# A change to a kernel

A Trainium2 kernel in Tile. Each change is traced through the code before it is run; then its result is given, and at the end why.

## The inputs

From the reference program:

~~~python
D_MODEL = 1024
BATCH = 1
SEQ = 1024
DEPTH = 2
GRID_W = 64
CHUNK = 128
Q_BLOCK = 128
D_A = D_MODEL // 2
H_A = 8
HD_A = D_A // H_A
D_B = D_MODEL // 2
HEAD_DIM = 64
H_B = D_B // HEAD_DIM
KV_HEADS = 2
Q_PER_KV = H_B // KV_HEADS
D_KV = KV_HEADS * HEAD_DIM
ROPE_AXIS_DIM = HEAD_DIM // 2
ROPE_THETA = 10000.0
EPS = 1e-6
SPLITS = (D_A, D_A, D_A, D_B, D_KV, D_KV, D_B)
D_IN = sum(SPLITS)
D_MIX = D_A + D_B
DEPTH_2 = 1
N_MIXERS = 4
NORM_EPS = 1e-6
GLA_HEADS = 4
GLA_DK = D_MODEL // 2
GLA_DV = D_MODEL
GLA_RANK = 16
GLA_TAU = 16.0
GLA_CHUNK = 64
GLA_IN = 2 * GLA_DK + 2 * GLA_DV + GLA_RANK
RWKV_HEAD = 64
RWKV_HEADS = D_MODEL // RWKV_HEAD
RWKV_DECAY_RANK = 64
RWKV_A_RANK = 64
RWKV_GATE_RANK = 128
RWKV_GN_EPS = 64e-5
RWKV_SHIFT_MIXES = 6
SB_HEADS = 16
SB_HEAD_DIM = D_MODEL // SB_HEADS
SB_BLOCK = 128
ML_HEADS = 4
ML_DK = D_MODEL // 2
ML_DV = D_MODEL
ML_CHUNK = 64
ML_IN = 2 * ML_DK + 2 * ML_DV + 2 * ML_HEADS
FFN_DIM = 2816
CONV_WIDTH = 3
def setup_inputs(seed=0):
    out = dict(first_inputs(seed))
    for name, value in second_inputs(seed + 1).items():
        if name != "x":
            out[name + "_2"] = value
    return out
def setup_inputs(seed=0):
    import zlib
    import numpy as np
    out = dict(_drawn_inputs(seed))
    spreads = {}
    factors = {'ln_a_b': 2.915,
     'q_norm_g': 8.0,
     'k_norm_g': 8.0,
     'l0_norm1_2': 3.939,
     'l0_gla_b_alpha_2': 3.648,
     'l0_gla_out_norm_2': 8.0,
     'l0_norm2_2': 6.1,
     'l0_ffn_conv_b_2': 6.28,
     'final_norm_2': 2.891}
    for name, (base, spread) in spreads.items():
        noise = np.random.default_rng([zlib.crc32(name.encode()), seed]).standard_normal(out[name].shape)
        drawn = base * np.exp(spread * noise) if base else spread * noise
        out[name] = jnp.asarray(drawn.astype(out[name].dtype))
    for name, factor in factors.items():
        out[name] = (out[name] * factor).astype(out[name].dtype)
    return out
~~~

## The kernel

This version passes the check below. Parts that the changes do not touch are left out, as marked.

~~~python
from contextlib import ExitStack
import numpy as np
import concourse.bass as bass
import concourse.tile as tile
from concourse import mybir
F32 = mybir.dt.float32
F32R = mybir.dt.float32r
U32 = mybir.dt.uint32
AF = mybir.ActivationFunctionType
ALU = mybir.AluOpType
AX = mybir.AxisListType
PSUM = bass.MemoryType.PSUM
DRAM = bass.MemoryType.DRAM
EPS = 1e-6
NT = 8
KT = 8
FT = 22
N_WARM = 20
ALPHA, SB = 4, 1
FG, DEC = 2, 0
HP = 10
GU, PU, YU, LAG = 2, 1, 7, 3
HO = 50
TB, TM = 16, 2
NU = (1, 2, 3)
TG = ["tr", "tr", "o", "tr", "tr", "o"]
MAP = {0: (0, 1), 2: (0,), 4: (1,), 6: (0,), 8: (1,)}
MIDS = (4,)
OWN = (90,)
W5 = (87, 88, 91, 92, 93)
def build(tc, a):
    nc = tc.nc
    seq = [0]
    def T(pool, shape, tag, dt=F32, bufs=None):
        seq[0] += 1
        return pool.tile(shape, dt, tag=tag, name=f"{tag}_{seq[0]}", bufs=bufs)
    def opened(stack, name, side="left"):
        return stack.enter_context(tc.tile_pool(name=name, bufs=1, side=side, reuse_waits="tile"))
    def opened_psum(stack, name):
        return stack.enter_context(tc.tile_pool(name=name, bufs=1, space=PSUM, reuse_waits="tile"))
    def tt(out, in0, in1, op, eng=None):
        (eng or nc.vector).tensor_tensor(out=out, in0=in0, in1=in1, op=op)
    def stt(out, in0, scalar, in1, op0, op1):
        nc.vector.scalar_tensor_tensor(out=out, in0=in0, scalar=scalar, in1=in1, op0=op0, op1=op1)
    def mm(out, lhsT, rhs, start, stop):
        nc.tensor.matmul(out, lhsT, rhs, start=start, stop=stop)
    def act(out, in_, func, **kw):
        nc.scalar.activation(out=out, in_=in_, func=func, **kw)
    def load(out, in_):
        nc.sync.dma_start(out=out, in_=in_)
    def split(hi, lo, src, on_act=False):
        if on_act:
            nc.scalar.copy(hi, src)
        else:
            nc.vector.tensor_copy(hi, src)
        tt(lo, src, hi, ALU.subtract)
    top = ExitStack()
    top.enter_context(tc.manual_schedule(engines={mybir.EngineType.PE}))
    cst = opened(top, "cst")
    dram = top.enter_context(tc.tile_pool(name="dram", bufs=1, space=DRAM))
    ident = T(cst, [128, 128], "ident")
    load(ident, a["cst"][:, 0:128])
    identr = T(cst, [128, 128], "identr", F32R)
    nc.vector.tensor_copy(identr, ident)
    nhalf = T(cst, [128, 8], "nhalf")
    nc.vector.memset(nhalf, -0.5)
    def rstd_of(ss, n=1):
        v = T(cst, [128, n], f"ve{n}", bufs=4)
        nc.vector.tensor_scalar(out=v, in0=ss, scalar1=EPS, scalar2=None, op0=ALU.add)
        r = T(cst, [128, n], f"rs{n}", bufs=4)
        tt(r, v, nhalf[:, 0:n], ALU.pow, nc.gpsimd)
        return r
    def bcast(p, src, n, tag, bufs=1):
        t = T(p, [128, n], tag, bufs=bufs)
        load(t, src.broadcast_to([128, n]))
        return t
    xpool = opened(top, "xpool")
    def big(i, dt=F32R):
        return T(xpool, [128, 8192], f"X{i}", dt)
    def hT_half(i):
        return big(i).rearrange("p (s k t) -> p s k t", s=2, k=KT)
    class Weights:
        def __init__(self, names, p, p5, n5):
            self.p, self.p5, self.n5 = p, p5, n5
            self.chunks = [a[m][i] for m in names for i in range(a[m].shape[0])]
            self.done = []
            self.at = 0
        def get(self, n=1, ahead=4, on_act=False):
            i, self.at = self.at, self.at + n
            self.fill(ahead, on_act)
            return self.done[i:i + n]
        def fill(self, ahead, on_act=False):
            while len(self.done) < min(self.at + ahead, len(self.chunks)):
                i = len(self.done)
                if i in OWN:
                    raw = T(self.own, [128, 1024], "raw2")
                else:
                    raw = T(self.p, [128, 1024], "raw", bufs=2)
                load(raw, self.chunks[i])
                if i < 62 and (i - 62) % 8 > 2 or i in W5:
                    w = T(self.p5, [128, 2, 1024], "w5", F32R, bufs=5)
                else:
                    w = T(self.p, [128, 2, 1024], "w", F32R, bufs=3)
                split(w[:, 0], w[:, 1], raw, on_act)
                self.done.append(w)
    def to_T(src, dst, c0, ps_pool, n, k0=0, tag="tr"):
        for j in range(0, n, 4):
            ps = T(ps_pool, [128, 4, 128], tag, bufs=2 if tag == "tr" else 1)
            for k in range(4):
                nc.tensor.transpose(ps[:, k], src[:, (j + k) * 128:(j + k + 1) * 128], ident)
            split(dst[:, 0, k0 + j:k0 + j + 4, c0:c0 + 128],
                  dst[:, 1, k0 + j:k0 + j + 4, c0:c0 + 128], ps, on_act=True)
    def norm_scale(xt, xn, g, junk=None):
        ss = T(cst, [128, 1], "ss", bufs=4)
        act(xn if junk is None else junk, xt, AF.Square, scale=1.0 / 32, accum_out=ss)
        r = rstd_of(ss)
        stt(xn, xt, r, g, ALU.mult, ALU.mult)
    def steps3(ps, L, R, ks, first, last):
        for k in ks:
            mm(ps, L(k, 0), R(k, 0), k == first, False)
            mm(ps, L(k, 0), R(k, 1), False, False)
            mm(ps, L(k, 1), R(k, 0), False, k == last)
    def mm3(ps, L, R, n):
        steps3(ps, L, R, range(n), 0, n - 1)
    def stat(hT, t):
        h, c = hT[t // 4], (t % 4) * 128
        return lambda k, s: h[:, s, k, c:c + 128]
    def wcols(ws, ncol):
        per = 1024 // ncol
        v = [w.rearrange("p s (k c) -> p s k c", c=ncol) for w in ws]
        return lambda k, s: v[k // per][:, s, k % per, :]
    def tok(src, t):
        return src[t * 128:(t + 1) * 128, :]
    class Norms:
        def __init__(self, src, g, tile=None, ps_pool=None, ahead=2):
            self.src, self.g, self.tile, self.ps, self.ahead = src, g, tile, ps_pool, ahead
            self.raw, self.ready, self.at, self.hT = [], [], 0, []
        def fetch(self, xt=None):
            xt = self.tile("xt") if xt is None else xt
            load(xt, tok(self.src, len(self.raw)))
            self.raw.append(xt)
        def start(self, xn=None, junk=None):
            t = len(self.ready)
            if t < NT:
                if t == len(self.raw):
                    self.fetch()
                xn = self.tile("xn") if xn is None else xn
                norm_scale(self.raw[t], xn, self.g, junk)
                self.ready.append(xn)
        def turn(self, j, tag="tr"):
            if self.at % 4 == 0 and j == 0:
                self.hT.append(hT_half(self.at // 4))
            t = self.at
            to_T(self.ready[t][:, 512 * j:], self.hT[t // 4], (t % 4) * 128, self.ps, 4, 4 * j, tag)
            self.at += j
        def next(self):
            if self.at == NT:
                return
            while len(self.ready) < min(NT, self.at + self.ahead):
                self.start()
            self.turn(0)
            self.turn(1)
            self.start()
    x_cur = a["x"]
    sW = ExitStack()
    pW = opened(top, "pW")
    W = Weights(["w_in0", "w_out0", "w_in1", "w_out1", "gla_w_in", "gla_w_out", "w_up", "w_down"],
                pW, opened(sW, "pW5"), 94)
    g_pre = T(cst, [128, 1024], "gpre")
    norms = Norms(x_cur, g_pre)
    for l in range(2):
        sP = ExitStack()
        psL = opened_psum(sP, f"psA{l}")
        def tr(dt=F32):
            return T(psL, [128, 4, 128], "tr", dt, bufs=2)
        x_new = T(dram, [1024, 1024], f"x{l}")
        q_d = T(dram, [1024, 512], f"q{l}")
        y_d = T(dram, [1024, 512], f"y{l}")
        gb_d = T(dram, [512, 1024], f"gb{l}")
        sE = ExitStack()
        pE = opened(sE, f"pE{l}", "right")
        vn = [T(pE, [128, NT, 512], f"vn{s}", F32R) for s in range(2)]
        sN = ExitStack()
        pN = opened(sN, f"pN{l}", "right")
        norms.tile, norms.ps = lambda tag: T(pN, [128, 1024], tag, bufs=2), psL
        if l == 0:
            norms.fetch()
            load(g_pre, a["pre_g"][0:1, :].broadcast_to([128, 1024]))
            warm = tr()
            for _ in range(N_WARM):
                mm(warm[:, 0], ident, ident, True, True)
            norms.start()
            ws = W.get(4, 0, True)
            norms.start()
            norms.next()
        else:
            norms.start()
            norms.start()
            ws = W.get(4)
        hT = norms.hT
        lng = bcast(pE, a["ln_a_g"][l:l + 1, :], 512, "lng")
        lnb = bcast(pE, a["ln_a_b"][l:l + 1, :], 512, "lnb")
        sb = T(pE, [128, 8], "sb")
        load(sb, a["sb"][l])
        def token_block(ws, ncol, use, after=None, mid=None):
            for t in range(NT):
                ps = T(psL, [128, 512], "mm", bufs=6)[:, 0:ncol]
                for ks in (range(0, 4), range(4, KT)):
                    steps3(ps, stat(hT, t), wcols(ws, ncol), ks, 0, KT - 1)
                    if mid is not None and ks[0] == 0:
                        mid(t)
                use(t, ps)
                if after is not None:
                    after(t)
        def use_v(t, ps):
            st = T(pE, [128, 6], "bn", bufs=2)
            nc.vector.bn_stats(out=st, in_=ps)
            mv = T(pE, [128, 2], "mv", bufs=2)
            nc.vector.bn_aggr(out=mv, in_=st)
            r = rstd_of(mv[:, 1:2])
            v1 = T(pE, [128, 512], "t1", bufs=4)
            stt(v1, ps, mv[:, 0:1], lng, ALU.subtract, ALU.mult)
            stt(v1, v1, r, lnb, ALU.mult, ALU.add)
            split(vn[0][:, t], vn[1][:, t], v1, on_act=True)
# ... lines 225 to 230 left out
        def spatial(h):
            ps = T(psL, [128, 512], "mm", bufs=6)
            mm3(ps, lambda k, s: wsT[:, s, h * 128:h * 128 + 128],
                lambda k, s: vn[s][:, :, h * 64:h * 64 + 64], 1)
            act(yA[:, :, h * 64:h * 64 + 64], ps.rearrange("p (c d) -> p c d", d=64),
                AF.Identity, bias=sb[:, h:h + 1])
        late = []
        def use_g(t, ps):
            th = T(pE, [128, 512], "t1", bufs=4)
            act(th, ps, AF.Tanh, scale=0.5)
            stt(th, th, 1.0, ps, ALU.add, ALU.mult)
            late.append((t, th))
            if t >= 2:
                while late:
                    i, x = late.pop(0)
                    stt(yA[:, i], x, 0.5, yA[:, i], ALU.mult, ALU.mult)
        def after_g(t):
            if t == 1:
                for h in range(8):
                    spatial(h)
        token_block(W.get(4), 512, use_g, after_g)
        def use_u(t, ps):
            tt(yA[:, t], ps, yA[:, t], ALU.mult)
            load(tok(y_d, t), yA[:, t])
# ... lines 255 to 260 left out
        V = T(pR, [128, NT, 2, 192], "V", F32R)
# ... lines 262 to 299 left out
        def turn_k(t):
            kd = kds.pop(t)
            pk = tr(F32R)[:, 0:2]
            for s in range(2):
                nc.tensor.transpose(pk[:, s], kd[:, s], identr)
            for v in range(2):
                for e in range(2):
                    nc.scalar.copy(Kst[64 * e:64 * e + 64, :, v, t * 128:t * 128 + 128], pk[64 * v:64 * v + 64])
        token_block(W.get(2), 256, use_kv, lambda t: turn_k(t - 3) if t >= 3 else None)
        qTs, qss = {}, {}
        def use_q(t, ps):
            qr = T(pT, [128, 512], "t1", bufs=2)
            rope(qr, T(pT, [128, 512], "sq", bufs=2), T(pT, [128, 512], "qn", bufs=2), ps, 8, 0, t)
            if t == 0:
                qss[0] = T(pT, [128, 8, 2, 64], "qs", F32R)
                split_q(0, qr)
            else:
                load(tok(q_d, t), qr)
        def split_q(qt, q):
            split(qss[qt][:, :, 0], qss[qt][:, :, 1], q.rearrange("p (h d) -> p h d", d=64))
        def prep_turn(g):
            qt, kv = divmod(g, 2)
            qT = qTs[g] = T(pR, [128, 4, 128], "qT", F32R, bufs=2)
            pq = tr(F32R)
            for k in range(4):
                nc.tensor.transpose(pq[:, k], qss[qt][:, 4 * kv + k].rearrange("p s d -> p (s d)"), identr)
            nc.scalar.copy(qT, pq)
        token_block(W.get(4), 512, use_q, lambda t: kds and turn_k(min(kds)))
        ws = W.get(4)
        def gate_b(u, ps, th):
            hf, j = 1 - u // 4, u % 4
            for k in range(0, KT, 2):
                steps3(ps, wcols(ws[j:j + 1], 128), lambda k, s: hT[hf][:, s, k, :], range(k, k + 2), 0, KT - 1)
                if k < KT - 2:
                    yield
            act(th, ps, AF.Tanh, scale=0.5)
            stt(th, th, 1.0, ps, ALU.add, ALU.mult)
            load(gb_d[j * 128:(j + 1) * 128, hf * 512:hf * 512 + 512], th)
            yield
        for u in range(6):
            for _ in gate_b(u, T(psL, [128, 512], "mm", bufs=6), T(pT, [128, 512], "t1", bufs=2)):
                pass
            if u in (1, 2):
                prep_turn(u - 1)
        sT_.close()
        sP.close()
        sB = ExitStack()
        psL = opened_psum(sB, f"psB{l}")
        pB = opened(sB, f"pB{l}", "right")
        pQ = opened(sB, f"pQ{l}", "right")
        g_post = bcast(cst, a["post_g"][l:l + 1, :], 1024, "gpost")
        g_pre = bcast(cst, a["pre_g"][1:2, :] if l == 0 else a["norm1"], 1024, "gpre")
        XB = big(1, F32).rearrange("p (u k) -> p u k", u=8)
        qf, ya = XB[:, 7, 0:512], XB[:, 7, 512:1024]
        count = [0, 0]
        Ps, gbs, pos, yTs = {}, {}, {}, {}
        def prep_load(qt):
            gbs[qt] = T(pB, [128, 4, 128], "gb", bufs=2)
            for j in (0, 2):
                load(gbs[qt][:, j:j + 2], gb_d[128 * j:128 * j + 256, qt * 128:qt * 128 + 128]
                     .rearrange("(j p) t -> p j t", p=128))
            if qt:
                load(qf, tok(q_d, qt))
                qss[qt] = T(pQ, [128, 8, 2, 64], "qs", F32R)
                split_q(qt, qf)
        def scores(g):
            qt, kv = divmod(g, 2)
            sm = T(pQ, [128, 4], "sm", bufs=3)
            P = {}
            for hh in (0, 2, 1, 3):
                ps = T(psL, [128, 1024], "S", bufs=2)
                for c in range(2):
                    for s in range(2):
                        mm(ps[:, 512 * c:512 * c + 512], qTs[g][:, hh],
                           Kst[:, s, kv, 512 * c:512 * c + 512], s == 0, s == 1)
                    if c == 0:
                        yield
                nm = T(pQ, [128, 1], "nm", bufs=4)
                nc.vector.reduce_max(out=nm, in_=ps, axis=AX.X, negate=True)
                P[hh] = XB[:, count[1] % 7]
                count[1] += 1
                act(P[hh], ps, AF.Exp, bias=nm, accum_out=sm[:, hh:hh + 1])
                if hh == 3:
                    ri = T(pQ, [128, 4], "ri", bufs=3)
                    nc.vector.reciprocal(ri, sm)
                    rb = T(pQ, [128, 4, 64], "rb")
                    nc.vector.tensor_copy(rb, ri.unsqueeze(2).broadcast_to([128, 4, 64]))
                    Ps[g] = P, rb
                yield
        def turn(g, u):
            qt, kv = divmod(g, 2)
            P, rb = Ps[g]
            pr, k2 = divmod(u, 4)
            third = 8 * g + u < TB and (8 * g + u) % TM == TM - 1
            ptr = T(psL, [128, 4, 128], "o" if third else "tr", bufs=1 if third else 2)
            ptr = ptr.rearrange("p (k e) t -> p k e t", k=2)
            for k in range(2):
                for e in range(2):
                    kt = 2 * k2 + k
                    nc.tensor.transpose(ptr[:, k, e], P[pr + 2 * e][:, kt * 128:kt * 128 + 128], ident)
            PT = XA[:, count[0] % 8]
            count[0] += 1
            split(PT[:, 0], PT[:, 1], ptr, on_act=True)
            return PT
        def gate(g):
            qt, kv = divmod(g, 2)
            rb = Ps[g][1]
            pr_ = tr()[:, 0:2]
            for j in range(2):
                nc.tensor.transpose(pr_[:, j], rb[:, 2 * j:2 * j + 2].rearrange("p h d -> p (h d)"), ident)
            gr = gbs[qt][:, 2 * kv:2 * kv + 2]
            stt(gr, gr, 0.5, pr_, ALU.mult, ALU.mult)
        def attend(g, u, PT):
            qt, kv = divmod(g, 2)
            pr, k2 = divmod(u, 4)
            if k2 == 0:
                pos[pr] = T(psL, [128, 512], "po", bufs=1)[:, 0:256]
            po = pos[pr]
            for k in range(2):
                kt = 2 * k2 + k
                for s in range(2):
                    mm(po, V[:, kt, kv, pr * 64:pr * 64 + 128], PT[:, s, k].rearrange("p h t -> p (h t)"),
                       kt == 0 and s == 0, kt == 7 and s == 1)
            if k2 == 3:
                mine, other = slice(64 * pr, 64 * pr + 64), slice(64 - 64 * pr, 128 - 64 * pr)
                ol = T(pB, [128, 256], "ol")
                with tc.high_priority(HO):
                    nc.scalar.copy(ol[mine], po[other])
                    tt(ol[mine], po[mine], ol[mine], ALU.add)
                gr = gbs[qt][mine, 2 * kv:2 * kv + 2]
                tt(gr, ol[mine].rearrange("p (j t) -> p j t", j=2), gr, ALU.mult)
                if kv == 1 and pr == 1:
                    yb = yTs[qt, 1] = T(pB, [128, 2, 4, 128], "yb", F32R)
                    split(yb[:, 0], yb[:, 1], gbs.pop(qt), on_act=True)
        def turn_ya(qt):
            load(ya, tok(y_d, qt))
            yTs[qt, 0] = T(pB, [128, 2, 4, 128], "ya", F32R)
            to_T(ya, yTs[qt, 0], 0, psL, 4)
        def project(qt):
            xt = T(pB, [128, 1024], "xt")
            load(xt, tok(x_cur, qt))
            tmp = T(pB, [128, 1024], "tmp")
            ss = T(cst, [128, 2], "ss2", bufs=2)
            for c in range(2):
                ps = T(psL, [128, 512], "o", bufs=1) if qt < NT - 2 + (c == 0) else T(psL, [128, 1024], "S", bufs=2)[:, 0:512]
                for k in range(KT):
                    steps3(ps, lambda k, s: yTs[qt, k // 4][:, s, k % 4, :], wcols(wo[4 * c:4 * c + 4], 512),
                           [k], 0, KT - 1)
                    if k < KT - 1:
                        yield
                sl = slice(512 * c, 512 * c + 512)
                act(tmp[:, sl], ps, AF.Square, scale=1.0 / 32, accum_out=ss[:, c:c + 1])
                tt(tmp[:, sl], ps, g_post[:, sl], ALU.mult)
                if c == 1:
                    s = T(cst, [128, 1], "ss", bufs=4)
                    tt(s, ss[:, 0:1], ss[:, 1:2], ALU.add)
                    r = rstd_of(s)
                    stt(xt, tmp, r, xt, ALU.mult, ALU.add)
                    load(tok(x_new, qt), xt)
                yield
        wo = W.get(8, 0)
        units = [gate_b(6, T(psL, [128, 512], "o", bufs=1), T(pB, [128, 1024], "xt")[:, 0:512]),
                 gate_b(7, T(psL, [128, 512], "po", bufs=1), T(pB, [128, 1024], "tmp")[:, 0:512])]
        for i, _ in enumerate(scores(0)):
            next(units[i // 4])
        XA = big(0).rearrange("p (u s k h t) -> p u s k h t", u=8, s=2, k=2, h=2)
        prep_load(0)
        norms = Norms(x_new, g_pre, ps_pool=psL)
        lag, queue, stepped = [], [], [None]
        def step(*ks):
            if queue and stepped[0] != (g, u) and queue[0][1] % 8 in ks:
                next(queue[0][0])
                stepped[0] = g, u
                queue[0][1] += 1
                if queue[0][1] == 16:
                    queue.pop(0)
        for g in range(2 * NT):
            qt, kv = divmod(g, 2)
            nxt = scores(g + 1) if g + 1 < 2 * NT else iter(())
            if kv == 0 and qt + 1 < NT:
# ... lines 480 to 482 left out
            for u in range(8):
                if kv == 0 and u == 2 and qt > 0:
                    queue.append([project(qt - 1), 0])
                PT = turn(g, u)
                next(nxt, None)
                if u == GU:
                    gate(g)
                if u == PU and g + 2 < 2 * NT:
                    prep_turn(g + 2)
                step(1, 2, 3, 4, 5, 6, 7)
                if kv == 1 and u == YU:
                    turn_ya(qt)
                lag.append((g, u, PT))
                if len(lag) > LAG:
                    attend(*lag.pop(0))
                step(0)
                if g == 2 * NT - 1 and u in NU:
                    i = NU.index(u) + 1
                    norms.fetch(XB[:, i])
                    norms.start(XB[:, i], XB[:, 3 if i < 3 else 4])
        queue.append([project(NT - 1), 0])
        while lag:
            attend(*lag.pop(0))
        tags = iter(TG)
        for p, n in queue:
            for i in range(n, 16):
                if p is queue[-1][0]:
                    for j in MAP.get(i, ()):
                        norms.turn(j, next(tags))
                next(p)
        sB.close()
# ... lines 514 to 519 left out
    W.own = pY
# ... lines 521 to 534 left out
    was = T(pG, [128, 8, 128], "kk", F32R)
    def f4(dt=F32):
        return T(pG4, [128, NT, 128], "f4", dt, bufs=5)
    def pair():
        return T(W.p5, [128, 2, 1024], "w5", F32R, bufs=5)
    def f3(ps, L, R, start=True, stop=True):
        mm(ps, L[0], R[0], start, False)
        mm(ps, L[0], R[1], False, False)
        mm(ps, L[1], R[0], False, stop)
    norms.tile, norms.ps = lambda tag: f4().rearrange("p t i -> p (t i)"), psG
    norms.start()
    norms.start()
    on = bcast(cst, a["gla_out_norm"], 1024, "gpost")
    def gmm(n=512, tag="mm"):
        return T(psG, [128, 512], tag, bufs=2)[:, 0:n]
    def split_alpha():
        wal = f4()
        load(wal, a["w_alpha_down"])
        nc.vector.tensor_copy(was, wal)
        w4, r4 = (x.rearrange("p k (b u i) -> p k b u i", u=2, i=16) for x in (was, wal))
        tt(w4[:, :, :, 1], r4[:, :, :, 1], w4[:, :, :, 0], ALU.subtract)
        wu = f4().rearrange("p t i -> p (t i)")[:, 0:512]
        load(wu, a["w_alpha_up"])
        nc.vector.tensor_copy(wup, wu)
        nc.vector.tensor_scalar(out=wu, in0=wu, scalar1=cols[:, 0:1], scalar2=None, op0=ALU.mult)
        stt(wup, wup, cols[:, 1:2], wu, ALU.mult, ALU.add)
    def alpha_low():
        for hf in range(2):
            ps = gmm()
            for k in range(KT):
                for s in range(2):
                    mm(ps, was[:, k], hT[hf][:, s, k, :], k == 0 and s == 0, k == KT - 1 and s == 1)
            sl = aT[:, hf * 512:hf * 512 + 512]
            act(sl, ps, AF.Identity, bias=cols[:, 2:3])
            tt(sl[64:96], ps[64:96], sl[64:96], ALU.subtract)
    ch = lambda x: x.rearrange("p t (c i) -> p t c i", c=2)
    def decays(h):
        z = T(psG, [128, NT, 128], "big")
        flat = lambda x: x.rearrange("p t i -> p (t i)")
        bl = T(pG, [128, NT, 1], "bl")
        bs, ep, en = f4(), f4(), f4()
        parts = [slice(4 * hf, 4 * hf + 4) for hf in range(2)]
        for hf, ts_ in enumerate(parts):
            mm(flat(z[:, ts_]), wup[:, h * 128:h * 128 + 128], aT[:, hf * 512:hf * 512 + 512], True, True)
        act(bs, z, AF.Abs)
        act(bs, bs, AF.Exp, scale=-1.0)
        act(bs, bs, AF.Ln, bias=1.0)
# ... lines 582 to 590 left out
        act(bl, bl, AF.Exp, scale=1.0 / 16)
# ... lines 592 to 594 left out
    def chunks(h, v, rs, kT, sT, qq, gd):
        S = Sp = None
        for t in range(NT):
# ... lines 598 to 604 left out
            if t < NT - 1:
                with tc.high_priority(HP):
# ... lines 607 to 611 left out
                    S = Sn
# ... lines 613 to 622 left out
    ws = W.get(2, 1)
    hT = norms.hT
    for h in range(4):
# ... lines 626 to 628 left out
        def of(x):
            return lambda t: [x[:, s, 128 * t:128 * t + 128] for s in range(2)]
        def v(t):
            return [vs[t // 4][:, s, t % 4] for s in range(2)]
        for t in range(NT):
# ... lines 634 to 636 left out
            for half in range(2):
                steps3(ps, stat(hT, t), wcols(ws, 256), range(4 * half, 4 * half + 4), 0, KT - 1)
                if half == 0 and (t == 6 if h == 0 else t == DEC):
                    dec = decays(h)
            split(*v(t), ps, on_act=True)
            if h == 0:
                if t:
                    norms.next()
                if t == ALPHA:
                    split_alpha()
        ep, en, gd = dec
        kk = T(pG, [128, NT, 128], "kk")
        ke = f4()
        ws = W.get(1, 2)
        for hf in range(2):
            ps = gmm().rearrange("p (t i) -> p t i", t=4)
            mm3(ps.rearrange("p t i -> p (t i)"), wcols(ws, 128), lambda k, s: hT[hf][:, s, k, :], KT)
            ts_ = slice(4 * hf, 4 * hf + 4)
            tt(kk[:, ts_], ps, en[:, ts_], ALU.mult)
            n = 4 - hf
            ts_ = slice(4 * hf, 4 * hf + n)
            tt(ke[:, ts_], kk[:, ts_], gd[:, ts_].broadcast_to([128, n, 128]), ALU.mult)
        sT = f4()
        nc.gpsimd.memset(sT, 0.0)
        sp = T(pG, [128, 2, 1024], "sp", F32R)
        sc = T(psG, [128, NT, 128], "big")
        def score(hf):
            ts_ = slice(4 * hf, 4 * hf + 4)
            for i in range(4 * hf, 4 * hf + 4):
                mm(sc[:, i], kk[:, i], qq[:, i], True, True)
            nc.vector.copy_predicated(sT[:, ts_], mask.bitcast(U32).unsqueeze(1).broadcast_to([128, 4, 128]), sc[:, ts_])
            split(halves(sp)[:, 0, ts_], halves(sp)[:, 1, ts_], sT[:, ts_], on_act=True)
        qq = T(cst, [128, 1024], "gpre").rearrange("p (t i) -> p t i", t=NT)
        qp, kp = pair(), pair()
        halves = lambda x: x.rearrange("p s (t i) -> p s t i", t=NT)
        ws = W.get(1, 2)
        for hf in range(2):
            ps = gmm().rearrange("p (t i) -> p t i", t=4)
            mm3(ps.rearrange("p t i -> p (t i)"), wcols(ws, 128), lambda k, s: hT[hf][:, s, k, :], KT)
            ts_ = slice(4 * hf, 4 * hf + 4)
            if hf == 1:
                score(0)
            stt(qq[:, ts_], ps, 128.0 ** -0.5, ep[:, ts_], ALU.mult, ALU.mult)
            split(halves(qp)[:, 0, ts_], halves(qp)[:, 1, ts_], qq[:, ts_], on_act=True)
            n = 4 - hf
            pt = T(psG, [128, 4, 128], "tr", bufs=2)[:, 0:n]
            for k in range(n):
                nc.tensor.transpose(pt[:, k], ke[:, 4 * hf + k], ident)
            ts_ = slice(4 * hf, 4 * hf + n)
            split(halves(kp)[:, 0, ts_], halves(kp)[:, 1, ts_], pt, on_act=True)
        rs = []
        run = chunks(h, v, rs, of(kp), of(sp), of(qp), gd)
        ws = W.get(2, 3 if h == 3 else 1)
        for t in range(NT):
# ... lines 691 to 700 left out
            act(r_, ps, AF.Tanh, scale=0.5)
            stt(r_, r_, 1.0, ps, ALU.add, ALU.mult)
            if t >= NT - 7 + len(MIDS) - 1:
                next(run)
            if h == 3 and t == 4:
                y0 = f4().rearrange("p t i -> p (t i)")
                load(y0, tok(y_d, 0))
            elif h == 3 and t > 5:
                to_T(y0[:, 512 * (t - 6):], yTs[0][t - 6], 0, psG, 4)
    sG.close()
    pH = opened(sH, "pH", "right")
    psH = opened_psum(sH, "psH")
    g_pre = bcast(cst, a["norm2"], 1024, "gpre")
    hT = [hT_half(0), hT_half(1)]
    wo = W.get(8, 0)
    def turn_y(t):
        y = yrs.pop(t)
        yTs[t] = [T(pH, [128, 2, 4, 128], f"yT{j}", F32R, bufs=2) for j in range(2)]
        for j in range(2):
            to_T(y[:, 512 * j:], yTs[t][j], 0, psH, 4)
            yield
    def turn_x(t):
        xn = T(pH, [128, 1024], "xn", bufs=3)
        norm_scale(xts.pop(t), xn, g_pre)
        for j in (0, 4):
            to_T(xn[:, 128 * j:], hT[t // 4], (t % 4) * 128, psH, 4, j)
            yield
    xts, yrs = {}, {}
    for t in range(NT):
        for i in range(max(t, 1), min(t + 2, NT - 1) + 1):
            if i not in yTs and i not in yrs:
                yrs[i] = T(pH, [128, 1024], "yr", bufs=2)
                nc.scalar.dma_start(out=yrs[i], in_=tok(y_d, i))
        ty = turn_y(t + 1) if t + 1 < NT else iter(())
        tx = turn_x(t - 1) if t else iter(())
        xt = xts[t] = T(pH, [128, 1024], "xt", bufs=3)
        load(xt, tok(x_cur, t))
        for c in range(2):
            ps = T(psH, [128, 512], "mm", bufs=4)
            for half in range(2):
                steps3(ps, lambda k, s: yTs[t][k // 4][:, s, k % 4, :], wcols(wo[4 * c:4 * c + 4], 512),
                       range(4 * half, 4 * half + 4), 0, KT - 1)
                for step in ((), (tx,), (ty, tx), (ty,))[2 * c + half]:
                    next(step, None)
            sl = slice(512 * c, 512 * c + 512)
            tt(xt[:, sl], xt[:, sl], ps, ALU.add)
            if t == NT - 1 and c == 0:
                W.fill(3)
        load(tok(x_new, t), xt)
    xn = T(cst, [128, 1024], "gpost")
    norm_scale(xts[NT - 1], xn, g_pre)
    sH.close()
    sW.close()
    x_cur = x_new
    sF = ExitStack()
    pF = opened(sF, "pF", "right")
    gs = T(pF, [128, FT, 1024], "gs")
    cw = T(pF, [128, 2 * FT, 3], "cw")
    load(cw, a["conv_w"])
    cb = T(pF, [128, 2 * FT], "cb")
    load(cb, a["conv_b"])
    sU = ExitStack()
    pU = opened(sU, "pU", "right")
    psU = opened_psum(sU, "psU")
    cv = {}
    def up_mm(ps, w, hf):
        mm3(ps[:, 512 * hf:512 * hf + 512], w, lambda k, s: hT[hf][:, s, k, :], KT)
    def up_use(n, ps):
        i, g = divmod(n, 2)
        j = i + FT * g
        c = cv[g] = T(pU, [128, 1024], f"c{g}")
        act(c, ps, AF.Identity, scale=cw[:, j, 2:3], bias=cb[:, j:j + 1])
        stt(c[:, 1:], ps[:, :1023], cw[:, j, 1:2], c[:, 1:], ALU.mult, ALU.add)
        stt(c[:, 2:], ps[:, :1022], cw[:, j, 0:1], c[:, 2:], ALU.mult, ALU.add)
        if g == 1:
            th = T(pU, [128, 1024], "th")
            act(th, cv[0], AF.Tanh, scale=0.5)
            stt(th, th, 1.0, cv[0], ALU.add, ALU.mult)
            stt(gs[:, i], th, 0.5, cv[1], ALU.mult, ALU.mult)
    def gsplit(n):
        gT = gX[:, n % 4]
        split(gT[:, 0], gT[:, 1], gs[:, n % FT])
        return gT
    first = [(wcols(W.get(1, 2), 128), T(psU, [128, 1024], "u", bufs=3)) for _ in range(3)]
    for hf in range(2):
        for n, (w, ps) in enumerate(first):
            up_mm(ps, w, hf)
            if hf == 0 and n == 1:
                to_T(xn, hT[1], 384, psU, KT)
            if hf == 1:
                up_use(n, ps)
    for n in range(3, 2 * FT):
        w = wcols(W.get(1, 2), 128)
        ps = T(psU, [128, 1024], "u", bufs=3)
        up_mm(ps, w, 0)
        if n == 2 * FT - 1:
            gX = big(0).rearrange("p (u s k) -> p u s k", u=4, s=2)
            gTs = [gsplit(k) for k in range(2)]
        up_mm(ps, w, 1)
        up_use(n, ps)
    sU.close()
    sD = ExitStack()
    pD = opened(sD, "pD", "right")
    psD = opened_psum(sD, "psD")
    acc = big(1, F32).rearrange("p (t c) -> p t c", t=NT)
    load(acc, x_cur.rearrange("(t p) c -> p t c", p=128))
    gf = bcast(cst, a["final_norm"], 1024, "gpre")
    n = 0
    last = 4
    order = (6, 7, 0, 1, 2, 3, 4, 5)
    ssd = T(pD, [128, 2, NT], "ssd")
    rs = {}
    def rstd_last(t):
        ss = T(cst, [128, 1], "ss", bufs=4)
        tt(ss, ssd[:, 0, t:t + 1], ssd[:, 1, t:t + 1], ALU.add)
        rs[t] = rstd_of(ss)
    def finish(t):
        act(acc[:, t, 0:512], acc[:, t, 0:512], AF.Identity, scale=rs[t])
        yield
        stt(acc[:, t, 512:], acc[:, t, 512:], rs[t], gf[:, 512:], ALU.mult, ALU.mult)
        load(tok(a["out"], t), acc[:, t])
        yield
    for c in range(2):
        ps = [T(psD, [128, 512], f"d{t}") for t in range(NT)]
        gT, ww = {}, {}
        def down(t, ks):
            steps3(ps[t], lambda k, s: gT[k][:, s, t * 128:t * 128 + 128], lambda k, s: ww[k][:, s], ks, 0, FT - 1)
# ... lines 828 to 852 left out
    for _ in finish(order[-1]):
# ... lines 854 to 858 left out
def _rope_tables():
    inv = np.float32(10000.0) ** (-np.arange(0, 32, 2, dtype=np.float32) / np.float32(32))
    s = np.arange(1024)
    row, col = (s // 64).astype(np.float32), (s % 64).astype(np.float32)
    ar, ac = row[:, None] * inv[None, :], col[:, None] * inv[None, :]
    cos = np.concatenate([np.cos(ar), np.cos(ar), np.cos(ac), np.cos(ac)], 1)
    sin = np.concatenate([-np.sin(ar), np.sin(ar), -np.sin(ac), np.sin(ac)], 1)
    t = np.stack([cos, sin]).astype(np.float32).reshape(2, 8, 128, 64)
    return np.ascontiguousarray(t.transpose(2, 0, 1, 3))
def _constants():
    i = np.arange(128)
    low = (i == 33) | (i >= 96)
    cols = np.stack([low, 1 - 2 * low, (i >= 32) & (i < 64)], 1)
    return np.concatenate([np.eye(128), i[:, None] <= i[None, :], cols], 1).astype(np.float32)
def _cols(w, n):
    k, c = w.shape[0] // 128, w.shape[1] // n
    per = 1024 // n
    return w.reshape(k // per, per, 128, c, n).transpose(3, 0, 2, 1, 4).reshape(c * (k // per), 128, 1024)
# ... lines 877 to 886 left out
        ws = f["spatial_w"][l].transpose(2, 0, 1).reshape(1, 128, 1024)
# ... lines 888 to 899 left out
    up, bias = f["l0_gla_w_alpha_up_2"], f["l0_gla_b_alpha_2"][None]
# ... lines 901 to 904 left out
    up = f["l0_ffn_w_up_2"]
# ... lines 906 to 912 left out
def kernel(**inputs):
# ... lines 914 to 917 left out
    aps = {k: nc.dram_tensor(k, v.shape, mybir.dt.from_np(v.dtype), kind="ExternalInput").ap()
           for k, v in arrays.items()}
    aps["out"] = nc.dram_tensor("out", (1024, 1024), F32, kind="ExternalOutput").ap()
# ... lines 921 to 925 left out
~~~

## The check

Each version is built for the chip and then run in the instruction-level simulator with its race detector on. The run must end, and the outputs must be finite and agree with the reference within bounds. A version can fail by a data race, a semaphore race, a deadlock, NaN or inf, wrong values, a read of memory that it has not written, or a refusal by the build. The simulator fills memory that was never written with NaN and refuses most reads of bytes that still belong to an earlier tile. Tile gives a tile its slot at its first write; tiles of one tag take their slots in the order in which the code first writes them, while other ready work may be reordered; a deadlock over slots is found when the kernel is built.

## Change 1, to the kernel above

~~~diff
--- before.py
+++ after.py
@@ -15,7 +15,7 @@
 NT = 8
 KT = 8
 FT = 22
-N_WARM = 20
+N_WARM = 10
 ALPHA, SB = 4, 1
 FG, DEC = 2, 0
 HP = 10
@@ -75,10 +75,14 @@
         load(t, src.broadcast_to([128, n]))
         return t
     xpool = opened(top, "xpool")
-    def big(i, dt=F32R):
-        return T(xpool, [128, 8192], f"X{i}", dt)
+    def quarter(i, dt=F32R):
+        return T(xpool, [128, 4096], f"X{i}", dt)
+    def hT_quarter(i):
+        return quarter(i).rearrange("p (s k t) -> p s k t", s=2, k=4)
     def hT_half(i):
-        return big(i).rearrange("p (s k t) -> p s k t", s=2, k=KT)
+        return [hT_quarter(2 * i), hT_quarter(2 * i + 1)]
+    def feat(h):
+        return lambda k, s: h[k // 4][:, s, k % 4, :]
     class Weights:
         def __init__(self, names, p, p5, n5):
             self.p, self.p5, self.n5 = p, p5, n5
@@ -124,7 +128,7 @@
         steps3(ps, L, R, range(n), 0, n - 1)
     def stat(hT, t):
         h, c = hT[t // 4], (t % 4) * 128
-        return lambda k, s: h[:, s, k, c:c + 128]
+        return lambda k, s: h[k // 4][:, s, k % 4, c:c + 128]
     def wcols(ws, ncol):
         per = 1024 // ncol
         v = [w.rearrange("p s (k c) -> p s k c", c=ncol) for w in ws]
@@ -151,7 +155,7 @@
             if self.at % 4 == 0 and j == 0:
                 self.hT.append(hT_half(self.at // 4))
             t = self.at
-            to_T(self.ready[t][:, 512 * j:], self.hT[t // 4], (t % 4) * 128, self.ps, 4, 4 * j, tag)
+            to_T(self.ready[t][:, 512 * j:], self.hT[t // 4][j], (t % 4) * 128, self.ps, 4, 0, tag)
             self.at += j
         def next(self):
             if self.at == NT:
@@ -164,7 +168,7 @@
     x_cur = a["x"]
     sW = ExitStack()
     pW = opened(top, "pW")
-    W = Weights(["w_in0", "w_out0", "w_in1", "w_out1", "gla_w_in", "gla_w_out", "w_up", "w_down"],
+    W = Weights(["w_in0", "w_out0", "w_in1", "w_out1", "gla_w_in", "gla_w_out", "w_down"],
                 pW, opened(sW, "pW5"), 94)
     g_pre = T(cst, [128, 1024], "gpre")
     norms = Norms(x_cur, g_pre)
@@ -189,6 +193,13 @@
             warm = tr()
             for _ in range(N_WARM):
                 mm(warm[:, 0], ident, ident, True, True)
+            wide = [T(psL, [128, 512], "mm", bufs=6) for _ in range(2)]
+            for _ in range(3):
+                mm(wide[0], identr, identr.unsqueeze(1).broadcast_to([128, 4, 128]), True, True)
+            for _ in range(2):
+                for e in range(2):
+                    r = identr[64 * e:64 * e + 64]
+                    mm(wide[e], r, r.unsqueeze(1).broadcast_to([64, 4, 128]), True, True)
             norms.start()
             ws = W.get(4, 0, True)
             norms.start()
@@ -329,7 +340,7 @@
         def gate_b(u, ps, th):
             hf, j = 1 - u // 4, u % 4
             for k in range(0, KT, 2):
-                steps3(ps, wcols(ws[j:j + 1], 128), lambda k, s: hT[hf][:, s, k, :], range(k, k + 2), 0, KT - 1)
+                steps3(ps, wcols(ws[j:j + 1], 128), feat(hT[hf]), range(k, k + 2), 0, KT - 1)
                 if k < KT - 2:
                     yield
             act(th, ps, AF.Tanh, scale=0.5)
@@ -349,8 +360,8 @@
         pQ = opened(sB, f"pQ{l}", "right")
         g_post = bcast(cst, a["post_g"][l:l + 1, :], 1024, "gpost")
         g_pre = bcast(cst, a["pre_g"][1:2, :] if l == 0 else a["norm1"], 1024, "gpre")
-        XB = big(1, F32).rearrange("p (u k) -> p u k", u=8)
-        qf, ya = XB[:, 7, 0:512], XB[:, 7, 512:1024]
+        XB = [x[:, j] for x in (quarter(i, F32).rearrange("p (u k) -> p u k", u=4) for i in (2, 3)) for j in range(4)]
+        qf, ya = XB[7][:, 0:512], XB[7][:, 512:1024]
         count = [0, 0]
         Ps, gbs, pos, yTs = {}, {}, {}, {}
         def prep_load(qt):
@@ -376,7 +387,7 @@
                         yield
                 nm = T(pQ, [128, 1], "nm", bufs=4)
                 nc.vector.reduce_max(out=nm, in_=ps, axis=AX.X, negate=True)
-                P[hh] = XB[:, count[1] % 7]
+                P[hh] = XB[count[1] % 7]
                 count[1] += 1
                 act(P[hh], ps, AF.Exp, bias=nm, accum_out=sm[:, hh:hh + 1])
                 if hh == 3:
@@ -397,7 +408,7 @@
                 for e in range(2):
                     kt = 2 * k2 + k
                     nc.tensor.transpose(ptr[:, k, e], P[pr + 2 * e][:, kt * 128:kt * 128 + 128], ident)
-            PT = XA[:, count[0] % 8]
+            PT = XA[count[0] % 8]
             count[0] += 1
             split(PT[:, 0], PT[:, 1], ptr, on_act=True)
             return PT
@@ -462,7 +473,8 @@
                  gate_b(7, T(psL, [128, 512], "po", bufs=1), T(pB, [128, 1024], "tmp")[:, 0:512])]
         for i, _ in enumerate(scores(0)):
             next(units[i // 4])
-        XA = big(0).rearrange("p (u s k h t) -> p u s k h t", u=8, s=2, k=2, h=2)
+        XA = [x[:, j] for x in (quarter(i).rearrange("p (u s k h t) -> p u s k h t", u=4, s=2, k=2, h=2)
+                                for i in (0, 1)) for j in range(4)]
         prep_load(0)
         norms = Norms(x_new, g_pre, ps_pool=psL)
         lag, queue, stepped = [], [], [None]
@@ -498,8 +510,8 @@
                 step(0)
                 if g == 2 * NT - 1 and u in NU:
                     i = NU.index(u) + 1
-                    norms.fetch(XB[:, i])
-                    norms.start(XB[:, i], XB[:, 3 if i < 3 else 4])
+                    norms.fetch(XB[i])
+                    norms.start(XB[i], XB[3 if i < 3 else 4])
         queue.append([project(NT - 1), 0])
         while lag:
             attend(*lag.pop(0))
@@ -563,7 +575,7 @@
             ps = gmm()
             for k in range(KT):
                 for s in range(2):
-                    mm(ps, was[:, k], hT[hf][:, s, k, :], k == 0 and s == 0, k == KT - 1 and s == 1)
+                    mm(ps, was[:, k], feat(hT[hf])(k, s), k == 0 and s == 0, k == KT - 1 and s == 1)
             sl = aT[:, hf * 512:hf * 512 + 512]
             act(sl, ps, AF.Identity, bias=cols[:, 2:3])
             tt(sl[64:96], ps[64:96], sl[64:96], ALU.subtract)
@@ -650,7 +662,7 @@
         ws = W.get(1, 2)
         for hf in range(2):
             ps = gmm().rearrange("p (t i) -> p t i", t=4)
-            mm3(ps.rearrange("p t i -> p (t i)"), wcols(ws, 128), lambda k, s: hT[hf][:, s, k, :], KT)
+            mm3(ps.rearrange("p t i -> p (t i)"), wcols(ws, 128), feat(hT[hf]), KT)
             ts_ = slice(4 * hf, 4 * hf + 4)
             tt(kk[:, ts_], ps, en[:, ts_], ALU.mult)
             n = 4 - hf
@@ -672,7 +684,7 @@
         ws = W.get(1, 2)
         for hf in range(2):
             ps = gmm().rearrange("p (t i) -> p t i", t=4)
-            mm3(ps.rearrange("p t i -> p (t i)"), wcols(ws, 128), lambda k, s: hT[hf][:, s, k, :], KT)
+            mm3(ps.rearrange("p t i -> p (t i)"), wcols(ws, 128), feat(hT[hf]), KT)
             ts_ = slice(4 * hf, 4 * hf + 4)
             if hf == 1:
                 score(0)
@@ -711,7 +723,9 @@
     pH = opened(sH, "pH", "right")
     psH = opened_psum(sH, "psH")
     g_pre = bcast(cst, a["norm2"], 1024, "gpre")
-    hT = [hT_half(0), hT_half(1)]
+    A11, A12, A22 = (hT_quarter(i) for i in range(3))
+    sums = quarter(3, F32).rearrange("p (s k t) -> p s k t", s=2, k=4)
+    S1f, S3f = sums[:, 0], sums[:, 1]
     wo = W.get(8, 0)
     def turn_y(t):
         y = yrs.pop(t)
@@ -719,12 +733,42 @@
         for j in range(2):
             to_T(y[:, 512 * j:], yTs[t][j], 0, psH, 4)
             yield
+    def four_T(src, ps_pool):
+        ps = T(ps_pool, [128, 4, 128], "tr", bufs=2)
+        for k in range(4):
+            nc.tensor.transpose(ps[:, k], src[:, k * 128:(k + 1) * 128], ident)
+        return ps
+    def quarters(t, xn, ps_pool):
+        if t < 4:
+            for j, A in enumerate((A11, A12)):
+                to_T(xn[:, 512 * j:], A, t * 128, ps_pool, 4)
+                yield
+            return
+        c = slice((t - 4) * 128, (t - 3) * 128)
+        p21 = four_T(xn, ps_pool)
+        tt(S3f[:, :, c], A11[:, 0, :, c], p21, ALU.subtract)
+        nc.scalar.copy(S1f[:, :, c], p21)
+        tt(S3f[:, :, c], S3f[:, :, c], A11[:, 1, :, c], ALU.add)
+        yield
+        p22 = four_T(xn[:, 512:], ps_pool)
+        split(A22[:, 0, :, c], A22[:, 1, :, c], p22, on_act=True)
+        tt(S1f[:, :, c], S1f[:, :, c], p22, ALU.add)
+        yield
     def turn_x(t):
         xn = T(pH, [128, 1024], "xn", bufs=3)
         norm_scale(xts.pop(t), xn, g_pre)
-        for j in (0, 4):
-            to_T(xn[:, 128 * j:], hT[t // 4], (t % 4) * 128, psH, 4, j)
-            yield
+        yield from quarters(t, xn, psH)
+    raws = {}
+    def up_load(p):
+        raws[p] = [T(pF, [128, 1024], "rawx", bufs=2) if p % 2 else T(W.p, [128, 1024], "raw", bufs=2)
+                   for _ in range(2)]
+        for i in range(2):
+            load(raws[p][i], a["w_up"][2 * p + 1 - i])
+    def w_pair(i):
+        if i in (3, 5) or i > 5 and i % 4 == 1:
+            return T(pU, [128, 2, 1024], "wx", F32R)
+        return T(W.p, [128, 2, 1024], "w", F32R, bufs=3)
+    ops = {}
     xts, yrs = {}, {}
     for t in range(NT):
         for i in range(max(t, 1), min(t + 2, NT - 1) + 1):
@@ -745,16 +789,18 @@
             sl = slice(512 * c, 512 * c + 512)
             tt(xt[:, sl], xt[:, sl], ps, ALU.add)
             if t == NT - 1 and c == 0:
-                W.fill(3)
+                up_load(0)
+                ops[0] = [w_pair(0)]
+                split(ops[0][0][:, 0], ops[0][0][:, 1], raws[0][0], on_act=True)
         load(tok(x_new, t), xt)
     xn = T(cst, [128, 1024], "gpost")
     norm_scale(xts[NT - 1], xn, g_pre)
     sH.close()
     sW.close()
     x_cur = x_new
+    g_d = T(dram, [FT * 128, 1024], "gs")
     sF = ExitStack()
     pF = opened(sF, "pF", "right")
-    gs = T(pF, [128, FT, 1024], "gs")
     cw = T(pF, [128, 2 * FT, 3], "cw")
     load(cw, a["conv_w"])
     cb = T(pF, [128, 2 * FT], "cb")
@@ -762,47 +808,166 @@
     sU = ExitStack()
     pU = opened(sU, "pU", "right")
     psU = opened_psum(sU, "psU")
-    cv = {}
-    def up_mm(ps, w, hf):
-        mm3(ps[:, 512 * hf:512 * hf + 512], w, lambda k, s: hT[hf][:, s, k, :], KT)
-    def up_use(n, ps):
-        i, g = divmod(n, 2)
-        j = i + FT * g
-        c = cv[g] = T(pU, [128, 1024], f"c{g}")
-        act(c, ps, AF.Identity, scale=cw[:, j, 2:3], bias=cb[:, j:j + 1])
-        stt(c[:, 1:], ps[:, :1023], cw[:, j, 1:2], c[:, 1:], ALU.mult, ALU.add)
-        stt(c[:, 2:], ps[:, :1022], cw[:, j, 0:1], c[:, 2:], ALU.mult, ALU.add)
-        if g == 1:
-            th = T(pU, [128, 1024], "th")
-            act(th, cv[0], AF.Tanh, scale=0.5)
-            stt(th, th, 1.0, cv[0], ALU.add, ALU.mult)
-            stt(gs[:, i], th, 0.5, cv[1], ALU.mult, ALU.mult)
+    S1, S2, S3 = (T(pU, [128, 2, 4, 512], f"S{i}", F32R) for i in range(1, 4))
+    def up_ops(p):
+        r1, r2 = raws.pop(p)
+        lo, hi = slice(0, 512), slice(512, 1024)
+        w = ops.setdefault(p, [])
+        if not w:
+            w.append(w_pair(3 * p))
+            split(w[0][:, 0], w[0][:, 1], r1, on_act=True)
+        t23 = T(pU, [128, 1024], "t23")
+        tt(t23[:, hi], r2[:, hi], r2[:, lo], ALU.subtract, nc.gpsimd)
+        tt(r2[:, lo], r2[:, lo], r1[:, lo], ALU.subtract, nc.gpsimd)
+        tt(t23[:, lo], r2[:, hi], r2[:, lo], ALU.subtract, nc.gpsimd)
+        tt(r1[:, hi], r1[:, hi], t23[:, lo], ALU.subtract, nc.gpsimd)
+        for src in (r2, t23):
+            w.append(w_pair(3 * p + len(w)))
+            split(w[-1][:, 0], w[-1][:, 1], src, on_act=True)
+        w.append(T(pU, [128, 2, 512], "w4", F32R, bufs=2))
+        split(w[3][:, 0], w[3][:, 1], r1[:, hi], on_act=True)
+    def product(ps, p, i, half, A, first, last=True):
+        w = ops[p][i]
+        c = 512 * half
+        for k in range(4):
+            L = [w[:, s, c + 128 * k:c + 128 * k + 128] for s in range(2)]
+            R = [A[:, s, k, :] for s in range(2)]
+            for n, (x, y) in enumerate(((0, 0), (0, 1), (1, 0))):
+                nc.tensor.matmul(ps, L[x], R[y], start=first and k == n == 0, stop=k == 3 and n == 2,
+                                 skip_group_check=True)
+    def bank(tag):
+        return T(psU, [128, 512], tag, bufs=3)
+    st = {}
+    t1, t2 = slice(0, 512), slice(512, 1024)
+    def add(x, ps):
+        tt(x, x, ps, ALU.add)
+    def P1(p):
+        s = st[p] = {"a": bank("a"), "up": T(pU, [128, 1024], "up", bufs=2)}
+        product(s["a"], p, 0, 0, A11, True)
+        nc.scalar.copy(s["up"][:, t1], s["a"])
+    def P2(p):
+        b = bank("b")
+        product(b, p, 0, 1, A12, True)
+        add(st[p]["up"][:, t1], b)
+    def P5(p):
+        s = st[p]
+        s["c"], s["gate"] = bank("b"), T(pU, [128, 1024], "gate", bufs=2)
+        product(s["c"], p, 1, 0, S1, True)
+        nc.scalar.copy(s["gate"][:, t2], s["c"])
+    def P6(p):
+        s = st[p]
+        product(s["a"], p, 2, 0, S2, False)
+        nc.scalar.copy(s["gate"][:, t1], s["a"])
+    def P3(p):
+        s = st[p]
+        product(s["c"], p, 1, 1, S4, False)
+        add(s["gate"][:, t1], s.pop("c"))
+    def P7(p):
+        s = st[p]
+        product(s["a"], p, 2, 1, S3, False)
+        add(s["gate"][:, t2], s["a"])
+    def P4(p):
+        s = st[p]
+        product(s["a"], p, 3, 0, A22, False)
+        nc.scalar.copy(s["up"][:, t2], s["a"])
     def gsplit(n):
-        gT = gX[:, n % 4]
-        split(gT[:, 0], gT[:, 1], gs[:, n % FT])
+        raw = T(pF, [128, 1024], "rawx", bufs=2)
+        load(raw, tok(g_d, n % FT))
+        gT = gX[n % 4]
+        split(gT[:, 0], gT[:, 1], raw, on_act=True)
         return gT
-    first = [(wcols(W.get(1, 2), 128), T(psU, [128, 1024], "u", bufs=3)) for _ in range(3)]
-    for hf in range(2):
-        for n, (w, ps) in enumerate(first):
-            up_mm(ps, w, hf)
-            if hf == 0 and n == 1:
-                to_T(xn, hT[1], 384, psU, KT)
-            if hf == 1:
-                up_use(n, ps)
-    for n in range(3, 2 * FT):
-        w = wcols(W.get(1, 2), 128)
-        ps = T(psU, [128, 1024], "u", bufs=3)
-        up_mm(ps, w, 0)
-        if n == 2 * FT - 1:
-            gX = big(0).rearrange("p (u s k) -> p u s k", u=4, s=2)
-            gTs = [gsplit(k) for k in range(2)]
-        up_mm(ps, w, 1)
-        up_use(n, ps)
+    def conv(u, j, tag):
+        c = T(cst, [128, 1024], tag)
+        act(c, u, AF.Identity, scale=cw[:, j, 2:3], bias=cb[:, j:j + 1])
+        stt(c[:, 1:], u[:, :1023], cw[:, j, 1:2], c[:, 1:], ALU.mult, ALU.add)
+        stt(c[:, 2:], u[:, :1022], cw[:, j, 0:1], c[:, 2:], ALU.mult, ALU.add)
+        return c
+    def gated(p):
+        g = conv(st[p].pop("gate"), p, "gpre")
+        th = st[p]["th"] = T(pU, [128, 1024], "th")
+        act(th, g, AF.Tanh, scale=0.5)
+        stt(th, th, 1.0, g, ALU.add, ALU.mult)
+    def stored(p):
+        s = st.pop(p)
+        c = conv(s["up"], FT + p, "gpost")
+        stt(s["th"], s["th"], 0.5, c, ALU.mult, ALU.mult)
+        load(tok(g_d, p), s["th"])
+        del ops[p]
+    up_ops(0)
+    up_load(1)
+    P1(0)
+    P2(0)
+    up_ops(1)
+    for _ in quarters(NT - 1, xn, psU):
+        pass
+    P1(1)
+    P2(1)
+    for p in range(2):
+        b = bank("b")
+        product(b, p, 3, 0, A22, True)
+        nc.scalar.copy(st[p]["up"][:, t2], b)
+    pairs = [slice(0, 2), slice(2, 4)]
+    def split_sum(S, k, f):
+        split(S[:, 0, k], S[:, 1, k], f, on_act=True)
+    for k in pairs:
+        split_sum(S1, k, S1f[:, k])
+    tmp = [x.rearrange("p (k t) -> p k t", k=2) for x in (T(cst, [128, 1024], "gpre"), T(pU, [128, 1024], "th"))]
+    for s2, k in zip(tmp, pairs):
+        tt(s2, S1f[:, k], A11[:, 0, k], ALU.subtract)
+        tt(s2, s2, A11[:, 1, k], ALU.subtract)
+        split_sum(S2, k, s2)
+    for k in pairs:
+        split_sum(S3, k, S3f[:, k])
+    S4 = hT_quarter(3)
+    for s2, k in zip(tmp, pairs):
+        tt(s2, A12[:, 0, k], s2, ALU.subtract)
+        tt(s2, s2, A12[:, 1, k], ALU.add)
+        split_sum(S4, k, s2)
+    def sum21(p):
+        add(st[p]["up"][:, t2], st[p]["a"])
+    P5(0)
+    P5(1)
+    P6(0)
+    P7(0)
+    sum21(0)
+    P3(0)
+    gated(0)
+    stored(0)
+    up_load(2)
+    P6(1)
+    P7(1)
+    sum21(1)
+    up_ops(2)
+    P3(1)
+    gated(1)
+    stored(1)
+    for p in range(2, FT):
+        if p + 1 < FT:
+            up_load(p + 1)
+        P1(p)
+        P2(p)
+        P5(p)
+        if p > 2:
+            P4(p - 1)
+            stored(p - 1)
+        P6(p)
+        if p + 1 < FT:
+            up_ops(p + 1)
+        else:
+            W.fill(2, True)
+        P3(p)
+        P7(p)
+        gated(p)
+    gX = [x[:, u] for x in (quarter(i).rearrange("p (u s k) -> p u s k", u=2, s=2) for i in (0, 1))
+          for u in range(2)]
+    gTs = [gsplit(k) for k in range(2)]
+    P4(FT - 1)
+    stored(FT - 1)
     sU.close()
     sD = ExitStack()
     pD = opened(sD, "pD", "right")
     psD = opened_psum(sD, "psD")
-    acc = big(1, F32).rearrange("p (t c) -> p t c", t=NT)
+    acc = T(pD, [128, NT, 1024], "acc")
     load(acc, x_cur.rearrange("(t p) c -> p t c", p=128))
     gf = bcast(cst, a["final_norm"], 1024, "gpre")
     n = 0
~~~

### Trace

1. Hunks in order.
 - N_WARM falls from 20 to 10. `big` becomes `quarter` (tags X0..X3, 16 KiB each), `hT_half` returns two quarters, and `feat` and `stat` index `h[k // 4][:, s, k % 4]`.
 - `Norms.turn` writes `hT[t // 4][j]` with k0 = 0.
 - `w_up` leaves the `Weights` list.
 - Warm-up gains seven F32R matmuls into two "mm" banks, four of them with K = 64.
 - XB and XA become lists of eight slices over two quarters each.
 - The up projection becomes seven block products: A11, A12, A22, float32 sums in X3, then S1..S4. New tags include "wx", "w4", "t23", "up", "gate", "rawx", "a", "b".
 - `gs` moves to DRAM as `g_d`. `gX` moves to X0 and X1, and `acc` moves to pD.

2. Quarter layout. `turn(j)` transposes features 512j to 512j+511 into quarter j, slots 0..3. `stat` for k = 5 reads `h[1][:, s, 1]`, which is feature block 5. First trip t=0 writes X0 then X1, and t=4 opens X2 and X3. This is consistent.

3. XB and XA. Index 7 is the last slice of X3, and `qf` and `ya` use it; scores use `count % 7`, so they never touch it. `scores(0)` writes XB (X2, X3) after the hf=1 gates, u = 0..3. `gate_b(6)` and `gate_b(7)` have hf=0 and read X0 and X1, and XA is first written after them. At the end of a layer MAP holds six turns, so tokens 0..2 go into new X0/X1 tiles after the last `attend`. Token 4, which opens X2/X3, comes later, after the XB rows 1..3 were transposed. Finer tiles only split the releases.

4. Warm-up. Is the 3-D moving operand against a 2-D output legal? `spatial` already passes `[128, 8, 64]` to a `[128, 512]` output, and a zero step is an ordinary access pattern of 512 columns. Could the K=64 pair collide? e=0 writes `wide[0]` and e=1 writes `wide[1]`, so the two row tiles have separate banks; the Trainium skill's PSUM page names one shared bank as the danger between row tiles. The full-array matmuls into `wide[0]` share array rows with the e=0 tile, so they are not different row tiles of one mode. `identr` is written by `tensor_copy` beforehand. Nothing reads these banks.

5. Weight indices. The constant 62 marks the chunks of two layers; gla_w_in adds 24 and gla_w_out 8, giving 94 = n5. `wo = W.get(8, 0)` leaves `at` at 94. With `w_up` gone, `W.fill(2, True)` at p=21 loads chunks 94 and 95, the first of w_down. Neither is in W5 or OWN, so the closed pW5 is not used. The old last `W.get(1, 2)` likewise left two chunks ahead.

6. Algebra. The old `divmod(n, 2)` puts gate at even chunks, so r1 = `w_up[2p+1]` = up (U1, U2) and r2 = gate (G1, G2). `up_ops` gives w1 = [G1−U1, G2], w2 = [G2−G1+U1, G2−G1], w3 = U2−(G2−G1+U1). The split of r1 reads it before its high half is overwritten, and Tile orders that.
 - Sums: S1 = A21+A22, S3 = A11−A21, S2 = S1−A11, S4 = A12−S2, each with the low parts included.
 - up[t1] = P1+P2.
 - gate[t1] = (P1+P6)+(P5+P3).
 - gate[t2] = P5+(P1+P6+P7).
 - up[t2] = P1+P6+P7+w3·A22.
 These are Winograd's four outputs with the sign of the fourth product folded into w3. For p=0 and 1, A22·w3 goes to a "b" bank first, and `sum21` adds "a" after P7. Also right.

7. PSUM. Tags a(3)+b(3)+tr(2) = 8 banks. "a" stays live from P1(p) to P4(p), and P1(p+1) precedes P4(p), so two are live. "c" sits in "b" until P3. Does P6 accumulate on P1's data? Only P1 has start=True in that bank; transposes go to "tr", so no other start clears its bits. Each product ends with stop, and the intermediate ACT and DVE reads are ordered by Tile against the next product. The skill allows a synchronised read of a partial sum.

8. Weight slots, where a deadlock could sit. "w" has 3 slots and "wx" 1.
 - p=0: i=0,1,2 take the "w" slots of chunks 86, 89, 90. Chunks 86 and 89 end with c=0 and 90 with c=1, all matmuls already issued on PE. Closed.
 - p=1: i=3 wx, i=4 w (the slot of i=0, done after P1(0), P2(0)), i=5 wx, which needs P1(1) and P2(1). Those come later on PE; do they need i=5? They read only `ops[1][0]`, and the transposes between them use two fresh "tr" slots. No cycle.
 - p=2: i=6,7,8 take slots of 1, 2 and 4. i=4 frees at P3(1), which needs nothing of p=2.
 - p=3: 9 wx, 10 w, 11 w; 11 waits for P3(2). p=4: 12 w, 13 wx, 14 w.
 - Last, p=21: 63 w, 64 w, 65 wx, and the fill takes the slots of 62 and 63.
 Every wait points to PE work that does not need the waiter.

9. Other slots. Raw pairs alternate between "raw" (even p) and "rawx" (odd p), each freed by `up_ops` two pairs earlier. "up" and "gate" have two buffers and at most two live tiles. "th" serves `tmp[1]`, then `gated(p)` up to the store in `stored(p)`, which always precedes `gated(p+1)`. "gpre" goes from g_pre, read by the last `norm_scale`, to `tmp[0]`, then conv; "gpost" from xn, read by `quarters(7)`, to conv.

10. X slots. S4 takes X3 over `sums`; its first write follows `split_sum(S3, ...)` and the S2 reads, the last reads of `sums`. gX takes X0 and X1 after P1(21) and P2(21); P4(21) uses A22 in X2. The two early `gsplit` calls read rows 0 and 1 of `g_d`, stored long before.

11. First reads. `turn_x` reaches t=6 in the last trip, with both yields consumed by the two `tx` steps; t=7 comes through psU before S1. For t=4..7 columns t−4 of A11 were written at t=0..3. Each DVE operation has at most one PSUM input, and gpsimd sees only SBUF.

12. Space in the up phase: pU 49152+8192+4096+8192+8192+8192+4096 = 90112; pF 8928; xpool 65536; pW 32768. The old phase held 90112+736 in pF and 12288 in pU with the same xpool and pW, so the new sum (99040 against 103136) is smaller. The down phase loses 88 KiB and gains about 40.

13. Weighing. No printed line produces a fault. The riskiest access is i=5 into the single "wx" slot while its forerunner is still needed, closed by P1(1) and P2(1) reading only `ops[1][0]`. Residual doubt lies in the builder's treatment of K=64 warm-ups and `skip_group_check`, and in left-out uses of `hT`. A pass is the forecast.

Verdict before the run: it passes the check (chance of passing: 85 in 100).

### Result

The version passed the check. It also gave the right result on a Trainium2 chip.

## Why change 1 passed

A near version deadlocked:

~~~text
DeadlockException: Deadlock detected!
Tile raw_2493_15225 (needed by I-15227, InstDMACopy from kernel.py::50) is waiting for a slot of tag 'raw' of pool 'pW' (bufs=2); all of that tag's slots are held by raw_2447_14907, raw_2448_14908.
Tile w_2449_14911 (needed by I-14912, InstTensorCopy from kernel.py::53) is waiting for a slot of tag 'w' of pool 'pW' (bufs=3); all of that tag's slots are held by w_2240_13712, w_2339_14193, w_2341_14198.
Tile rawx_2503_15299 (needed by I-15301, InstDMACopy from kernel.py::50) is waiting for a slot of tag 'rawx' of pool 'pF' (bufs=2); all of that tag's slots are held by rawx_2466_14992, rawx_2467_14993.
[cut]
~~~

From that version to this one:

~~~diff
--- before.py
+++ after.py
@@ -725,5 +725,6 @@
     g_pre = bcast(cst, a["norm2"], 1024, "gpre")
     A11, A12, A22 = (hT_quarter(i) for i in range(3))
-    S1f, S3f = (quarter(3, F32).rearrange("p (s k t) -> p s k t", s=2, k=4)[:, s] for s in range(2))
+    sums = quarter(3, F32).rearrange("p (s k t) -> p s k t", s=2, k=4)
+    S1f, S3f = sums[:, 0], sums[:, 1]
     wo = W.get(8, 0)
     def turn_y(t):
~~~

The risk is the fp32 sums in X3. `quarter` makes a new tile of tag X3 at each call, and xpool has one slot per tag. Here `sums` is a single tile, and `S1f, S3f = sums[:, 0], sums[:, 1]` are two views of it, so both can be written token by token.

The near version called `quarter(3, F32)` once for each name. `quarters` writes `S3f` first, so that tile takes the slot. The next line, `nc.scalar.copy(S1f[:, :, c], p21)`, needs a second slot. It is free only after `split_sum(S3, ...)`, which needs the columns of tokens 4 to 7. The stuck copy keeps p21 in one of two "tr" banks, and PE, in manual order, likely stalls at a later transpose, short of token 7.

The message fits as the tail of that stall. `w_2449_14911`, named right after `raw_2447` and `raw_2448`, is likely `w_pair(0)`. The three "w" tiles that hold its slots are likely chunks 86, 89 and 90 of `wo`, still to be read by the stalled output projection. The raw and rawx waits are likely `up_load(2)` and `up_load(3)`. X3 is not in the uncut part, but the differing lines leave only it. The rule (slot at first write, one slot per tag) comes from the code and the stated check.

The trace in hindsight. The forecast was right; Step 8 decides most of it: its slot order (0, 1, 2, 4, then 6, 7, 8 into the slots of 1, 2 and 4) and the chunks 86, 89, 90 recount correctly, as do the 99040 and 103136 bytes of step 12 and the algebra of step 6. The gap is step 10: it follows X3 from `sums` to S4, but never asks whether S1f and S3f share one tile, which is where the near version broke. Step 13 names "wx" as riskiest instead. The result settles its doubts about the K=64 warm-up, `skip_group_check` and left-out uses of `hT`.

To carry over. When a change allocates tiles through a helper with a fixed tag and one buffer, count the calls: two names that are live together must be views of one tile, or the second one's first write waits for the first one's last read.
